# GLU epilogue on the vector engine: where the adaLN gate is multiplied in, and the link counts that go with it

A Trainium2 kernel in raw Bass, reviewed for correctness before it was run.

## The reference

~~~python
import math
import jax, jax.numpy as jnp
from jax import lax
import numpy as np
D_MODEL = 2048
BATCH = 1
SEQ = 256
DEPTH = 2
N_MIXERS = 2
N_S5 = (DEPTH + 1) // 2
N_DSA = DEPTH // 2
S5_GROUP = 16
S5_GROUPS = D_MODEL // S5_GROUP
S5_STATE = 64
DT_MIN = 0.001
DT_MAX = 0.1
N_HEADS = 16
HEAD_DIM = D_MODEL // N_HEADS
IDX_HEADS = 16
IDX_DIM = 64
TOPK_MAX = 256
Q_BLOCK = 128
ROPE_THETA = 10000.0
DSA_IN = 3 * D_MODEL + IDX_HEADS * IDX_DIM + IDX_HEADS + IDX_DIM
D_FF = ((8 * D_MODEL // 3 + 255) // 256) * 256
ALPHA = (2.0 * DEPTH) ** 0.25
BETA = (8.0 * DEPTH) ** -0.25
LN_EPS = 1e-5
kernel_name = "hybrid_s5_dsa_deepnorm_adaln"
def layer_norm(x, g, b):
    xf = x.astype(jnp.float32)
    mu = jnp.mean(xf, axis=-1, keepdims=True)
    var = jnp.mean(jnp.square(xf - mu), axis=-1, keepdims=True)
    y = (xf - mu) * lax.rsqrt(var + LN_EPS)
    return (y * g.astype(jnp.float32) + b.astype(jnp.float32)).astype(x.dtype)
def rope_tables(positions, dim):
    inv = 1.0 / (ROPE_THETA ** (jnp.arange(0, dim, 2, dtype=jnp.float32) / dim))
    ang = positions.astype(jnp.float32)[..., None] * inv
    return jnp.cos(ang), jnp.sin(ang)
def apply_rope(x, cos, sin):
    half = x.shape[-1] // 2
    xf = x.astype(jnp.float32)
    x1, x2 = xf[..., :half], xf[..., half:]
    cs, sn = cos[:, :, None, :], sin[:, :, None, :]
    return jnp.concatenate([x1 * cs - x2 * sn, x2 * cs + x1 * sn], axis=-1).astype(x.dtype)
def s5_mixer(h, in_w, a_re, a_im, log_dt, b_re, b_im, c_re, c_im, d_skip, glu_w, glu_b):
    Bsz, L, D = h.shape
    f32 = jnp.float32
    u = h @ in_w
    ug = u.reshape(Bsz, L, S5_GROUPS, S5_GROUP).astype(f32).astype(jnp.complex64)
    lam = lax.complex(a_re.astype(f32), a_im.astype(f32))
    dt = jnp.exp(log_dt.astype(f32))[:, None]
    lam_bar = jnp.exp(lam * dt)
    bmat = lax.complex(b_re.astype(f32), b_im.astype(f32))
    b_bar = ((lam_bar - 1.0) / lam)[..., None] * bmat
    bu = jnp.einsum('gnp,blgp->lbgn', b_bar, ug)
    a_seq = jnp.broadcast_to(lam_bar, (L,) + lam_bar.shape)
    def combine(left, right):
        a_l, b_l = left
        a_r, b_r = right
        return a_r * a_l, a_r[:, None] * b_l + b_r
    _, states = lax.associative_scan(combine, (a_seq, bu), axis=0)
    cmat = lax.complex(c_re.astype(f32), c_im.astype(f32))
    y = jnp.real(jnp.einsum('gpn,lbgn->blgp', cmat, states)).reshape(Bsz, L, D)
    y = y + d_skip.astype(f32) * u.astype(f32)
    g = jax.nn.gelu(y).astype(h.dtype)
    z = g @ glu_w + glu_b
    val, gate = jnp.split(z, 2, axis=-1)
    return val * jax.nn.sigmoid(gate)
def dsa_mixer(h, cos_h, sin_h, cos_i, sin_i, in_w, out_w):
    Bsz, L, D = h.shape
    f32 = jnp.float32
    k_top = min(TOPK_MAX, L // 4)
    proj = h @ in_w
    q, k, v, qi, wi, ki = jnp.split(
        proj, [D, 2 * D, 3 * D, 3 * D + IDX_HEADS * IDX_DIM, 3 * D + IDX_HEADS * IDX_DIM + IDX_HEADS], axis=-1)
    q = apply_rope(q.reshape(Bsz, L, N_HEADS, HEAD_DIM), cos_h, sin_h)
    k = apply_rope(k.reshape(Bsz, L, N_HEADS, HEAD_DIM), cos_h, sin_h)
    v = v.reshape(Bsz, L, N_HEADS, HEAD_DIM)
    qi = apply_rope(qi.reshape(Bsz, L, IDX_HEADS, IDX_DIM), cos_i, sin_i)
    ki = apply_rope(ki[:, :, None, :], cos_i, sin_i)[:, :, 0, :]
    wi = wi * (IDX_HEADS ** -0.5)
    key_pos = jnp.arange(L)
    gather = jax.vmap(lambda arr, idx: arr[idx])
    def block(i):
        start = i * Q_BLOCK
        qb = lax.dynamic_slice_in_dim(q, start, Q_BLOCK, axis=1)
        qib = lax.dynamic_slice_in_dim(qi, start, Q_BLOCK, axis=1)
        wib = lax.dynamic_slice_in_dim(wi, start, Q_BLOCK, axis=1)
        qpos = start + jnp.arange(Q_BLOCK)
        causal = key_pos[None, :] <= qpos[:, None]
        s_idx = jnp.einsum('bqhd,bsd->bqhs', qib, ki, preferred_element_type=f32) * (IDX_DIM ** -0.5)
        score = jnp.einsum('bqh,bqhs->bqs', wib.astype(f32), jax.nn.relu(s_idx))
        score = jnp.where(causal[None], score, -jnp.inf)
        _, sel = lax.top_k(score, k_top)
        valid = sel <= qpos[None, :, None]
        kg = gather(k, sel)
        vg = gather(v, sel)
        logits = jnp.einsum('bqhd,bqkhd->bhqk', qb, kg, preferred_element_type=f32) * (HEAD_DIM ** -0.5)
        logits = jnp.where(valid[:, None], logits, -jnp.inf)
        p = jax.nn.softmax(logits, axis=-1).astype(v.dtype)
        ob = jnp.einsum('bhqk,bqkhd->bqhd', p, vg)
        return ob.reshape(Bsz, Q_BLOCK, D)
    out = lax.map(block, jnp.arange(L // Q_BLOCK))
    out = jnp.transpose(out, (1, 0, 2, 3)).reshape(Bsz, L, D)
    return out @ out_w
def swiglu(h, w_in, w_out):
    g, u = jnp.split(h @ w_in, 2, axis=-1)
    return (jax.nn.silu(g) * u) @ w_out
def setup_inputs(seed: int = 0) -> dict:
    key = jax.random.key(seed)
    ks = jax.random.split(key, 24)
    f32 = jnp.float32
    D = D_MODEL
    def nrm(k, shape, scale):
        return jax.random.normal(k, shape, f32) * scale
    x = nrm(ks[0], (BATCH, SEQ, D), 1.0)
    c = nrm(ks[1], (BATCH, D), 1.0)
    positions = (jax.random.randint(ks[2], (BATCH, 1), 0, 4096) + jnp.arange(SEQ)[None, :]).astype(jnp.int32)
    ada_w = nrm(ks[3], (DEPTH, D, 6 * D), 0.1 * D ** -0.5)
    ada_b = nrm(ks[4], (DEPTH, 6 * D), 0.01)
    ln_g = 1.0 + nrm(ks[5], (DEPTH, 2, D), 0.02)
    ln_b = nrm(ks[6], (DEPTH, 2, D), 0.02)
    s5_in_w = nrm(ks[7], (N_S5, D, D), D ** -0.5)
    n_idx = jnp.arange(S5_STATE, dtype=f32)
    s5_a_re = -0.5 * jnp.exp(nrm(ks[8], (N_S5, S5_GROUPS, S5_STATE), 0.05))
    s5_a_im = math.pi * n_idx + nrm(ks[9], (N_S5, S5_GROUPS, S5_STATE), 0.05)
    s5_log_dt = jax.random.uniform(ks[10], (N_S5, S5_GROUPS), f32, math.log(DT_MIN), math.log(DT_MAX))
    s5_b_re = nrm(ks[11], (N_S5, S5_GROUPS, S5_STATE, S5_GROUP), (2 * S5_GROUP) ** -0.5)
    s5_b_im = nrm(ks[12], (N_S5, S5_GROUPS, S5_STATE, S5_GROUP), (2 * S5_GROUP) ** -0.5)
    s5_c_re = nrm(ks[13], (N_S5, S5_GROUPS, S5_GROUP, S5_STATE), S5_STATE ** -0.5)
    s5_c_im = nrm(ks[14], (N_S5, S5_GROUPS, S5_GROUP, S5_STATE), S5_STATE ** -0.5)
    s5_d = nrm(ks[15], (N_S5, D), 1.0)
    s5_glu_w = nrm(ks[16], (N_S5, D, 2 * D), D ** -0.5)
    s5_glu_w = s5_glu_w.at[:, :, :D].multiply(BETA)
    s5_glu_b = nrm(ks[17], (N_S5, 2 * D), 0.01)
    dsa_in_w = nrm(ks[18], (N_DSA, D, DSA_IN), D ** -0.5)
    dsa_out_w = nrm(ks[19], (N_DSA, D, D), BETA * D ** -0.5)
    ffn_w_in = nrm(ks[20], (DEPTH, D, 2 * D_FF), D ** -0.5)
    ffn_w_out = nrm(ks[21], (DEPTH, D_FF, D), BETA * D_FF ** -0.5)
    return {"x": x, "c": c, "positions": positions, "ada_w": ada_w, "ada_b": ada_b,
            "ln_g": ln_g, "ln_b": ln_b, "s5_in_w": s5_in_w, "s5_a_re": s5_a_re, "s5_a_im": s5_a_im,
            "s5_log_dt": s5_log_dt, "s5_b_re": s5_b_re, "s5_b_im": s5_b_im, "s5_c_re": s5_c_re,
            "s5_c_im": s5_c_im, "s5_d": s5_d, "s5_glu_w": s5_glu_w, "s5_glu_b": s5_glu_b,
            "dsa_in_w": dsa_in_w, "dsa_out_w": dsa_out_w, "ffn_w_in": ffn_w_in, "ffn_w_out": ffn_w_out}
def reference(x, c, positions, ada_w, ada_b, ln_g, ln_b, s5_in_w, s5_a_re, s5_a_im, s5_log_dt,
              s5_b_re, s5_b_im, s5_c_re, s5_c_im, s5_d, s5_glu_w, s5_glu_b, dsa_in_w, dsa_out_w,
              ffn_w_in, ffn_w_out):
    cos_h, sin_h = rope_tables(positions, HEAD_DIM)
    cos_i, sin_i = rope_tables(positions, IDX_DIM)
    c_act = jax.nn.silu(c)
    for i in range(DEPTH):
        mod = c_act @ ada_w[i] + ada_b[i]
        sh1, sc1, g1, sh2, sc2, g2 = [m[:, None, :] for m in jnp.split(mod, 6, axis=-1)]
        h = x * (1.0 + sc1) + sh1
        j = i // N_MIXERS
        if i % N_MIXERS == 0:
            y = s5_mixer(h, s5_in_w[j], s5_a_re[j], s5_a_im[j], s5_log_dt[j], s5_b_re[j], s5_b_im[j],
                         s5_c_re[j], s5_c_im[j], s5_d[j], s5_glu_w[j], s5_glu_b[j])
        else:
            y = dsa_mixer(h, cos_h, sin_h, cos_i, sin_i, dsa_in_w[j], dsa_out_w[j])
        x = layer_norm(ALPHA * x + (1.0 + g1) * y, ln_g[i, 0], ln_b[i, 0])
        h = x * (1.0 + sc2) + sh2
        x = layer_norm(ALPHA * x + (1.0 + g2) * swiglu(h, ffn_w_in[i], ffn_w_out[i]), ln_g[i, 1], ln_b[i, 1])
    return x
_drawn_inputs = setup_inputs
def setup_inputs(seed=0):
    import zlib
    import numpy as np
    out = dict(_drawn_inputs(seed))
    spreads = {}
    factors = {'ada_b': 4.95,
     's5_a_re': 64.0,
     's5_a_im': 36.584,
     's5_log_dt': 37.856,
     's5_b_re': 48.496,
     's5_b_im': 51.208,
     's5_c_re': 49.584,
     's5_c_im': 49.576,
     's5_glu_b': 8.0}
    for name, (base, spread) in spreads.items():
        noise = np.random.default_rng([zlib.crc32(name.encode()), seed]).standard_normal(out[name].shape)
        drawn = base * np.exp(spread * noise) if base else spread * noise
        out[name] = __import__('jax').numpy.asarray(drawn.astype(out[name].dtype))
    for name, factor in factors.items():
        out[name] = (out[name] * factor).astype(out[name].dtype)
    return out
~~~

## The kernel before

This version passed the check below.

Parts that the change does not touch are left out, as marked.

~~~python
from contextlib import ExitStack
import numpy as np
import concourse.bass as bass
from concourse import mybir
F32 = mybir.dt.float32
F32R = mybir.dt.float32r
I32 = mybir.dt.int32
ALU = mybir.AluOpType
ACT = mybir.ActivationFunctionType
AXX = mybir.AxisListType.X
ds = bass.ds
P = 128
SEQ = 256
TOK = SEQ // P
D = 2048
KT = D // P
DEPTH = 2
HEADS = 16
HD = D // HEADS
IDX_HEADS = 16
IDX_DIM = 64
TOPK = min(256, SEQ // 4)
D_FF = 5632
GROUPS = 128
GSIZE = 16
STATE = 64
ALPHA = (2.0 * DEPTH) ** 0.25
LN_EPS = 1e-5
ROPE_THETA = 10000.0
NB = 512
UK = 2
RING = 4
CW = 1024
STAGE = 2 * D // CW
COLS = 2 * STAGE
AW = 512
AU = D // P
LAPS = AU // RING
SHARED = 2
COL_PE = SHARED * LAPS
COL_DVE = STAGE * AU - COL_PE
ARING = 8
G = D // AW
STREAM = [(0, 0, 2 * D, 0, None), (G, 0, 5 * D, 1, None), (2 * G, 1, 2 * D, 0, None),
          (3 * G, 1, 0, None, 4 * KT), (5 * G, 1, 3 * D, None, 6 * KT), (7 * G, 1, 5 * D, 1, None)]
STREAMED = 8 * G
TC = 64
PAIRS = GROUPS // 2
TWO_PI = 6.283185307179586
# ... lines 50 to 52 left out
ROUND = 12582912.0
MASKED = -3.0e38
TAKEN = -3.3e38
UNSEEN = 1.0e30
# ... lines 57 to 65 left out
def build(nc, x, c, positions, ada_w, ada_b, ln_g, ln_b, s5_in_w, s5_a_re, s5_a_im, s5_log_dt, s5_b_re, s5_b_im,
          s5_c_re, s5_c_im, s5_d, s5_glu_w, s5_glu_b, dsa_in_w, dsa_out_w, ffn_w_in, ffn_w_out, consts, out):
    ctx = ExitStack()
    with ctx:
        K = 1024
        MAP = {}
# ... lines 72 to 82 left out
        ctx.enter_context(nc.sbuf_tensor("slab", [P, top[0] // 4], F32))
# ... lines 84 to 182 left out
        PS = [ctx.enter_context(nc.psum_tensor("psA", [P, TOK, NB], F32)),
              ctx.enter_context(nc.psum_tensor("psB", [P, TOK, NB], F32))]
        T = ctx.enter_context(nc.psum_tensor("psT", [P, 2, NB], F32))
        M = ctx.enter_context(nc.psum_tensor("psM", [P, 2, NB], F32))
        def sem(name):
            return ctx.enter_context(nc.semaphore(name))
# ... lines 189 to 216 left out
        class Run:
            def __init__(self, kind, n, w, col, row=0, units=KT // UK, layer=0, part=0, ada=(), before=None):
                self.kind, self.n, self.w, self.row, self.units = kind, n, w, row, units
                self.col = col
# ... lines 221 to 269 left out
        UNITS, TURNS, NORMS = unit, turn, norms
        AHEAD = RING - 1
# ... lines 272 to 307 left out
        def _(sp):
# ... lines 309 to 324 left out
            def ada_unit(first, k, layer, col):
                if not (isinstance(first, int) and first + k < ARING):
                    sp.wait_ge(ada_used, first + (k - ARING + 1))
                sp.dma_start(ada_raw[:, k % ARING], ada_w[layer, k * P:(k + 1) * P, ds(col, AW)]
                             ).then_inc(ada_landed[k % ARING], 16)
            def col_unit(ring, k, layer, col):
                sp.dma_start(col_raw[ring][:, k % RING], ada_w[layer, k * P:(k + 1) * P, ds(col, CW)]
                             ).then_inc(col_landed[k % RING], 16)
            def first_col_unit(m, k):
# ... lines 334 to 340 left out
            def w_unit(r, n, s, k, col):
                row = r.row + k * UK * P
                sp.dma_start(w_raw[:, n % RING, :, 0:r.width],
                             r.w[row:row + UK * P, ds(col, r.width)].rearrange("(k p) n -> p k n", p=P)
                             ).then_inc(w_landed[n % RING], 16)
            for k in range(AU):
# ... lines 347 to 361 left out
            for r in runs:
                if r is runs[0]:
                    sp.wait_ge(col_used, COL_PE)
                    sp.wait_ge(col_summed, COL_DVE)
                if r is glu:
                    sp.wait_ge(w_lo_ready, glu.unit)
                    layer, c0 = column_source(STAGE)
                    with sp.Fori(STAGE, 2 * STAGE) as m:
# ... lines 370 to 373 left out
                for i, q, q_first in iterations(sp, r):
# ... lines 375 to 380 left out
                    for n in range(r.per):
                        s, k = divmod(n, r.units)
                        first = isinstance(i, int) and i == 0 and n < RING
                        early = r is glu and n == r.units - 1
                        if first and r is glu:
                            sp.wait_ge(col_used, COL_PE + STAGE * AU + (n - RING + 1))
                        elif not (first and r is runs[0]) and not (r is glu and n == r.units):
                            sp.wait_ge(w_lo_ready, u + (n - RING + 1 + early))
                        if not (first and r is runs[0]):
                            w_unit(r, n, s, k, col[s])
                        if q is not None:
                            if r is glu and n == 1:
                                sp.wait_ge(s5_done, SEQ // TC)
                            for k in ada_at(n, r.per):
# ... lines 395 to 401 left out
        def _(pool):
# ... lines 403 to 411 left out
            def load_brow(q, q_first):
                chunk0, layer, c0, gate, _ = streamed(q_first)
                if gate is None:
                    return
                if not (isinstance(q, int) and q == 0):
                    pool.wait_ge(chunk_stored, q)
                pool.dma_start(brow[:], ada_b[layer:layer + 1, ds(q * AW + (c0 - chunk0 * AW), AW)].to_broadcast([P, AW])
                               ).then_inc(brow_landed, 16)
            def load_rows(norm, chunk):
# ... lines 421 to 424 left out
                for which, src in ((0, ln_g), (1, ln_b)):
                    pool.dma_start(lnrow[:, chunk % 2, which],
                                   src[norm // 2, norm % 2:norm % 2 + 1, chunk * NB:(chunk + 1) * NB].to_broadcast([P, NB])
                                   ).then_inc(rows_landed[chunk % 2], 16)
            for r in runs:
                if r.before == "ln":
                    if r.norm == 0:
                        pool.wait_ge(ps_free[1], glu.use[1] + glu.n)
                    if r.norm == 2:
                        pool.wait_ge(idx_full, TOK * IDX_HEADS)
                    for chunk in range(4):
                        load_rows(r.norm, chunk)
                if r is glu:
                    pool.wait_ge(s5_done, SEQ // TC)
                if r is attn_out:
# ... lines 440 to 442 left out
                    nc.gpsimd.affine_select(out=causal[:], in_=causal[:], compare_op=ALU.is_ge, fill=0.0, base=0,
                                            pattern=[[P, TOK], [-1, SEQ]], channel_multiplier=1).then_inc(constants, 1)
                if not r.ada and r.kind != "glu":
                    continue
                if r is s5_in:
                    pool.wait_ge(col_added, STAGE)
                for i, q, q_first in iterations(pool, r):
                    if r.kind == "glu":
                        pool.wait_ge(ps_free[1], r.use[1] + i)
                        for which, c0 in ((0, D), (1, 0)):
                            pool.dma_start(glub[:, which], s5_glu_b[0:1, ds(i * NB + c0, NB)].to_broadcast([P, NB])).then_inc(glub_landed, 16)
                    if q is not None:
                        load_brow(q, q_first)
# ... lines 456 to 458 left out
        def _(act):
# ... lines 460 to 482 left out
            def make_h(r):
                act.wait_ge(scale_ready, r.h0 // 4 + 1)
                for g in range(4):
                    act.wait_ge(T_full, r.hturn + g + 1)
                    if g >= 2:
                        act.wait_ge(h_ready, r.h0 + g - 1)
                    h32 = stg[g % 2][:].rearrange("p a (b t) -> p (a b) t", t=SEQ)
                    for j in range(4):
                        k = 4 * g + j
# ... lines 492 to 506 left out
            def s5():
# ... lines 508 to 521 left out
                for ch in range(SEQ // TC):
                    b = ch % 2
                    if ch == 0:
                        act.wait_ge(w_used, glu.unit)
                        act.wait_ge(chunk_stored, 2)
                    if ch >= 2:
# ... lines 528 to 551 left out
            def attention():
# ... lines 553 to 563 left out
                for a in range(TOK * HEADS + 2):
                    if a < TOK * HEADS:
                        N = (a // HEADS + 1) * P
# ... lines 567 to 571 left out
                    if 1 <= a <= TOK * HEADS:
                        b = a - 1
                        N = (b // HEADS + 1) * P
# ... lines 575 to 582 left out
            def finish(r, i, s):
                if r.kind in ("u", "v") or (r.kind == "ff" and s == 0):
                    act.wait_ge(w_used, product(r, i, s))
                if r.kind == "u":
                    nc.scalar.activation(stg[s][:], PS[s][:], ACT.Copy).then_inc(ps_free[s], 1)
                if r.kind == "ff" and s == 0:
                    act.wait_ge(ps_free[1], r.use[1] + i)
                    nc.scalar.activation(stg[0][:], PS[0][:], ACT.Silu).then_inc(ps_free[0], 1)
                if r.kind == "glu" and s == 0:
                    act.wait_ge(ps_free[0], r.use[0] + i + 1)
                    nc.scalar.activation(stg[0][:], stg[0][:], ACT.Sigmoid).then_inc(sigmoid_done, 1)
                if r.kind == "v":
                    nc.scalar.activation(v[:, :, cols(i, s)], PS[s][:], ACT.Copy).then_inc(ps_free[s], 1)
            def turned(r, i, s):
                if r.kind == "u":
                    read_T(r, i, s, uT[:, ds(i * 8 + s * 4, 4)])
                if r.kind == "rope":
                    read_T(r, i, s, qkT[:, ds(i * 8 + s * 4, 4)])
                if r.kind == "idx":
                    if s == 0:
                        act.wait_ge(row_used, 4 * (NORMS - 1))
                    read_T(r, i, s, qiT[:, 4 * s:4 * s + 4])
                if r.kind == "ff" and s == 1:
                    read_T(r, i, 0, aT_hi[:, ds(i * 4, 4)], hi=True)
                if r.kind == "ki" and s == 0:
                    read_T(r, i, 0, kiT[:])
            for r in runs:
# ... lines 610 to 617 left out
                if r is runs[0]:
                    act.wait_ge(dve_prep, 4)
                if r is runs[0] or r is glu:
                    for n in range(AHEAD):
                        hi_unit(r.unit, n)
                if r.before in ("x", "ln"):
                    make_h(r)
                for i, q, q_first in iterations(act, r):
# ... lines 626 to 628 left out
                    for n in range(r.per):
                        if n == 0 and last:
                            finish(*last, last[0].blocks - 1)
                        if r.blocks == 2 and n == r.units:
                            finish(r, i, 0)
                        if not (stop and n + AHEAD >= r.per):
                            hi_unit(u, n + AHEAD)
                        if n == 3 and last:
                            turned(*last, last[0].blocks - 1)
                        if r.blocks == 2 and n == r.units + 3:
                            turned(r, i, 0)
                if closes(r):
# ... lines 641 to 644 left out
        def _(vec):
            V = nc.vector
# ... lines 647 to 665 left out
            def store_chunk(q, q_first):
                chunk0, _, _, gate, column = streamed(q_first)
                vec.wait_ge(chunk_summed, q + 1)
                if gate is not None:
                    vec.wait_ge(brow_landed, (q - not_gates(q_first) + 1) * 16)
                    V.scalar_tensor_tensor(out=grow[:, ds((q - chunk0) * AW + gate * D, AW)], in0=M[:, 1], scalar=1.0,
                                           in1=brow[:], op0=ALU.add, op1=ALU.add).then_inc(chunk_stored, 1)
                else:
                    c = ds((q - chunk0) * (AW // P) + column, AW // P)
                    V.tensor_tensor(modcol[:, c], modcol[:, c], M[:, 1, 0:AW // P], ALU.add).then_inc(chunk_stored, 1)
            def col_unit(m, k):
# ... lines 677 to 707 left out
            link(V.tensor_scalar(turns[:], turns[:], -ROUND, None, ALU.add))
            for part in (C1, C2, C3):
                link(V.scalar_tensor_tensor(out=ang[:], in0=turns[:], scalar=-part, in1=ang[:], op0=ALU.mult, op1=ALU.add))
            LIM = 3.1415925
            link(V.tensor_scalar(turns[:], ang[:], LIM, -LIM, ALU.min, ALU.max))
# ... lines 713 to 737 left out
            vec.wait_ge(b_landed, 32)
            wide = [coef[ri][:].unsqueeze(2).to_broadcast([P, STATE, GSIZE]) for ri in range(2)]
            V.tensor_tensor(Btmp[0][:], Bnat[0][:], wide[0], ALU.mult)
            link(V.tensor_tensor(Btmp[1][:], Bnat[1][:], wide[1], ALU.mult))
# ... lines 742 to 781 left out
            def make_scale(r):
                at_ = (2 * r.layer + (r.kind == "ff")) * 2 * KT
                shift, scale = modcol[:, at_:at_ + KT], modcol[:, at_ + KT:at_ + 2 * KT]
                if r.before == "x":
# ... lines 786 to 799 left out
            def normalise(g):
                for t in range(TOK):
                    ins = V.tensor_scalar(xz[:, t, g * NB:(g + 1) * NB], xz[:, t, g * NB:(g + 1) * NB], mv[:, t, 0:1],
                                          rstd[:, t, 1:2], ALU.subtract, ALU.mult)
                return ins
            def make_h(r):
                if r.before == "ln":
                    moments(r.norm)
                make_scale(r)
                for g in range(5):
                    if g < 4 and r.before == "ln":
                        normalise(g).then_inc(xn_ready, 1)
                    if g >= 1:
                        vec.wait_ge(h_hi, r.h0 + g)
                        V.tensor_tensor(hT_lo[:, 4 * g - 4:4 * g].rearrange("p a t -> p (a t)"),
                                        stg[(g - 1) % 2][:].rearrange("p a t -> p (a t)"),
                                        hT_hi[:, 4 * g - 4:4 * g].rearrange("p a t -> p (a t)").bitcast(F32), ALU.subtract
                                        ).then_inc(h_ready, 1)
            def affine(norm, chunk, scale, last=None):
                vec.wait_ge(rows_landed[chunk % 2], 32 * (2 * norm + chunk // 2 + 1))
                part = xz[:, :, chunk * NB:(chunk + 1) * NB]
                gain, bias = (lnrow[:, chunk % 2, w].unsqueeze(1).to_broadcast([P, TOK, NB]) for w in range(2))
                V.scalar_tensor_tensor(out=part, in0=part, scalar=scale, in1=gain, op0=ALU.mult, op1=ALU.mult
                                       ).then_inc(gained, 1)
                vec.wait_ge(gained, 4 * norm + chunk + 1)
                V.scalar_tensor_tensor(out=part, in0=bias, scalar=scale, in1=part, op0=ALU.mult, op1=ALU.add
                                       ).then_inc(row_used if last is None else last, 1)
            def s5():
                n = 0
                def post(ch):
                    vec.wait_ge(y_full, ch + 1)
                    if ch >= 1:
                        vec.wait_ge(g_ready, ch)
                    link(V.tensor_tensor(y_in[:], uT[:, :, ch * TC:(ch + 1) * TC], dcol[:].unsqueeze(2).to_broadcast([P, KT, TC]), ALU.mult))
                    V.tensor_tensor(y_in[:].rearrange("p k t -> p (k t)"), y_in[:].rearrange("p k t -> p (k t)"),
                                    T[:].rearrange("p a n -> p (a n)"), ALU.add).then_inc(y_ready, 1)
# ... lines 836 to 839 left out
                for ch in range(SEQ // TC):
                    b = ch % 2
                    vec.wait_ge(bu_read, KT * (ch + 1))
                    for t in range(TC):
                        for half in range(2):
# ... lines 845 to 847 left out
                            s = carry[:, :, g] if t == 0 else st[b][:, t - 1, :, g]
                            V.tensor_tensor(prod[:, :, :, g], s.unsqueeze(1).to_broadcast([P, 2, 2, 32]), lam4[:, :, :, g],
                                            ALU.mult).then_inc(rec, 1)
                        for half in range(2):
# ... lines 852 to 858 left out
                        n += 6
                        if ch >= 1 and t == 24:
                            post(ch - 1)
                        if ch >= 1 and t == 36:
                            gelu_lo(ch - 1)
                    vec.wait_ge(rec, n)
                    V.tensor_copy(carry[:], st[b][:, TC - 1]).then_inc(states_ready, 1)
                    vec.wait_ge(states_ready, ch + 1)
                post(SEQ // TC - 1)
                vec.wait_ge(rows_turned, 1)
                for s in range(2):
                    c = slice((STAGE + 2 * s) * (CW // P), (STAGE + 2 * s + 2) * (CW // P))
                    part = modcol[:, c].rearrange("p (a b) -> p a b", a=2)
                    ins = V.tensor_tensor(part, part, PS[s][:, :, 0:CW // P], ALU.add)
                link(ins)
                gelu_lo(SEQ // TC - 1)
            def rope(r, i, s, heads, half, table):
                vec.wait_ge(w_used, product(r, i, s))
                vec.wait_ge(T_full, r.turn + i * r.turns + (s - 1 if s else -1) if r.kind != "ki" else r.turn)
                vec.wait_ge(rope_ready, r.roped + i * r.blocks + s)
                c0 = IDX_HEADS if r.kind == "ki" else 0
                wide = heads * 2 * half
                for t in range(TOK):
                    at0 = t * half + (0 if table == "h" else 2 * (HD // 2))
                    shape = [P, heads, 2, half]
                    cosb, sinb = (w[:, at0:at0 + half].unsqueeze(1).unsqueeze(1).to_broadcast(shape) for w in (cos_t, sin_t))
                    src = PS[s][:, t, c0:c0 + wide].rearrange("p (h x d) -> p h x d", x=2, d=half)
                    dst = stg[s][:, t, 0:wide].rearrange("p (h x d) -> p h x d", x=2, d=half)
                    other = rt[:, 0:wide].rearrange("p (h x d) -> p h x d", x=2, d=half)
                    V.tensor_tensor(dst, src, cosb, ALU.mult)
                    link(V.tensor_tensor(other, src, sinb, ALU.mult))
                    if t == TOK - 1 and r.kind != "ki":
                        vec.sem_inc(ps_free[s], 1)
                    V.tensor_tensor(dst[:, :, 0], dst[:, :, 0], other[:, :, 1], ALU.subtract)
                    ins = V.tensor_tensor(dst[:, :, 1], dst[:, :, 1], other[:, :, 0], ALU.add)
                    if t < TOK - 1:
                        link(ins)
                return ins
            def links(r):
                return {"u": (0, 0), "v": (0, 0), "ff": (0, 0), "z": (2, 2) if r.part == 2 else (1, 1), "glu": (0, 4),
                        "rope": (3, 3), "idx": (3, 3), "ki": (0, 4)}[r.kind]
            def attention():
                vec.wait_ge(constants, 7)
                vec.wait_ge(T_full, attn_out.turn)
                link(V.tensor_scalar(off[:], causal[:], -MASKED, MASKED, ALU.mult, ALU.add))
                n = 0
                for t in range(TOK):
                    N = (t + 1) * P
                    for h in range(IDX_HEADS):
                        vec.wait_ge(idx_relu, n + 1)
                        if h == 0:
                            V.tensor_scalar(score[:, 0, 0:N], relu[:, n % 2, 0:N], wic[:, t, 0:1], None, ALU.mult
                                            ).then_inc(idx_read, 1)
                        else:
                            vec.wait_ge(idx_read, n)
                            V.scalar_tensor_tensor(out=score[:, 0, 0:N], in0=relu[:, n % 2, 0:N], scalar=wic[:, t, h:h + 1],
                                                   in1=score[:, 0, 0:N], op0=ALU.mult, op1=ALU.add).then_inc(idx_read, 1)
                        n += 1
                    vec.wait_ge(idx_read, n)
                    link(V.tensor_tensor(score[:, 1, 0:N], score[:, 0, 0:N], causal[:, t, 0:N], ALU.mult))
                    link(V.tensor_tensor(score[:, 0, 0:N], score[:, 1, 0:N], off[:, t, 0:N], ALU.add))
                    for k in range(TOPK // 8):
                        a, b = k % 2, 1 - k % 2
                        link(V.max(best[:], score[:, a, 0:N]))
                        link(V.match_replace(score[:, b, 0:N], best[:], score[:, a, 0:N], TAKEN))
                    a = TOPK // 8 % 2
                    link(V.tensor_scalar(score[:, 1 - a, 0:N], score[:, a, 0:N], (MASKED + TAKEN) / 2, None, ALU.is_le))
                    link(V.tensor_tensor(score[:, a, 0:N], score[:, 1 - a, 0:N], causal[:, t, 0:N], ALU.mult))
                    link(V.tensor_scalar(selb[:, t, 0:N], score[:, a, 0:N], -1.0, UNSEEN, ALU.add, ALU.mult))
                A = TOK * HEADS
                def o_lo(g):
                    t, h = divmod(4 * g, HEADS)
                    vec.wait_ge(o_hi, g + 1)
                    V.tensor_tensor(hT_lo[:, h:h + 4, t * P:(t + 1) * P], M[:, g % 2].rearrange("p (h t) -> p h t", t=P),
                                    hT_hi[:, h:h + 4, t * P:(t + 1) * P].bitcast(F32), ALU.subtract).then_inc(o_ready, 1)
                for a in range(A + 1):
                    if a < A:
                        t = a // HEADS
                        N = (t + 1) * P
                        vec.wait_ge(lg_full, a + 1)
                        if a >= 2:
                            vec.wait_ge(exp_done, a - 1)
                        link(V.scalar_tensor_tensor(out=logit[:, a % 2, 0:N], in0=PS[a % 2][:, a // 2 % 2, 0:N], scalar=HD ** -0.5,
                                                    in1=selb[:, t, 0:N], op0=ALU.mult, op1=ALU.add))
                        link(V.reduce_max(soft[:, a % 4, 0:1], logit[:, a % 2, 0:N], AXX))
                        V.tensor_scalar(soft[:, a % 4, 1:2], soft[:, a % 4, 0:1], -1.0, None, ALU.mult).then_inc(lg_ready, 1)
                    if a >= 1:
                        b = a - 1
                        N = (b // HEADS + 1) * P
                        vec.wait_ge(exp_done, b + 1)
                        link(V.reciprocal(soft[:, b % 4, 3:4], soft[:, b % 4, 2:3]))
                        V.tensor_scalar(prob[:, b % 2, 0:N], prob[:, b % 2, 0:N], soft[:, b % 4, 3:4], None, ALU.mult
                                        ).then_inc(p_ready, 1)
                    if a % 4 == 3 and a >= 7:
                        o_lo(a // 4 - 1)
                o_lo(A // 4 - 1)
            def chain_at(r, i, s):
                chain[0] = r.chain + i * sum(links(r)) + s * links(r)[0]
            def finish(r, i, s):
                full = r.use[s] + i + 1
                if r.kind == "z":
                    vec.wait_ge(w_used, product(r, i, s))
                    c = cols(i, s)
                    gate = 0 if r is attn_out else D
                    g = grow[:, ds(gate + i * (2 * NB) + s * NB, NB)].unsqueeze(1).to_broadcast([P, TOK, NB])
                    V.tensor_tensor(stg[s][:], PS[s][:], g, ALU.mult).then_inc(ps_free[s], 1)
                    vec.wait_ge(ps_free[s], full)
                    link(V.tensor_tensor(xz[:, :, c], xz[:, :, c], stg[s][:], ALU.add))
                    if r.part == 2:
                        for t in range(TOK):
                            ins = V.bn_stats(stats[:, t, ds(i * 2 + s, 1)].rearrange("p a b -> p (a b)"), xz[:, t, c])
                        link(ins)
                if r.kind == "glu":
                    vec.wait_ge(w_used, product(r, i, s))
                    if s == 0:
                        vec.wait_ge(glub_landed, i * 32 + 32)
                    V.tensor_tensor(stg[s][:], PS[s][:], glub[:, s].unsqueeze(1).to_broadcast([P, TOK, NB]), ALU.add
                                    ).then_inc(ps_free[s], 1)
                if r.kind == "glu" and s == 1:
                    vec.wait_ge(ps_free[1], full)
                    vec.wait_ge(sigmoid_done, i + 1)
                    link(V.tensor_tensor(stg[1][:], stg[0][:], stg[1][:], ALU.mult))
                    c = ds(i * NB, NB)
                    g = grow[:, c].unsqueeze(1).to_broadcast([P, TOK, NB])
                    link(V.tensor_tensor(stg[1][:], stg[1][:], g, ALU.mult))
                    link(V.tensor_tensor(xz[:, :, c], xz[:, :, c], stg[1][:], ALU.add))
                    for t in range(TOK):
                        ins = V.bn_stats(stats[:, t, ds(i, 1)].rearrange("p a b -> p (a b)"), xz[:, t, c])
                    link(ins)
                if r.kind == "ff" and s == 1:
                    vec.wait_ge(ps_free[0], r.use[0] + i + 1)
                    vec.wait_ge(w_used, product(r, i, 1))
                    V.tensor_tensor(stg[1][:], stg[0][:], PS[1][:], ALU.mult).then_inc(ps_free[1], 1)
                if r.kind in ("rope", "idx"):
                    heads, half, table = (4, 64, "h") if r.kind == "rope" else (8, 32, "i")
                    rope(r, i, s, heads, half, table).then_inc(rope_ready, 1)
                if r.kind == "ki":
                    link(rope(r, i, 0, 1, 32, "i"))
                    V.tensor_copy(stg[0][:, :, 64:128], stg[0][:, :, 0:64]).then_inc(rope_ready, 1)
                    V.tensor_scalar(wic[:], PS[0][:, :, 0:IDX_HEADS], IDX_HEADS ** -0.5, None, ALU.mult
                                    ).then_inc(ps_free[0], 1)
            def turned(r, i, s):
                if r.kind == "ff" and s == 1:
                    vec.wait_ge(T_hi, r.aT0 + i + 1)
                    V.tensor_tensor(aT_lo[:, ds(i * 4, 4)].rearrange("p a t -> p (a t)"), T[:].rearrange("p a t -> p (a t)"),
                                    aT_hi[:, ds(i * 4, 4)].rearrange("p a t -> p (a t)").bitcast(F32), ALU.subtract
                                    ).then_inc(T_free, 1)
            for r in runs:
                if r.before == "s5":
                    s5()
                elif r.before == "attention":
                    attention()
                if r is runs[0] or r is glu:
                    for n in range(AHEAD):
                        lo_unit(r.unit, n)
                if r.before in ("x", "ln"):
                    make_h(r)
                if r.before == "x":
                    vec.wait_ge(T_full, r.hturn + 4)
                    link(V.tensor_scalar(xz[:].rearrange("p a d -> p (a d)"), xz[:].rearrange("p a d -> p (a d)"), ALPHA,
                                         None, ALU.mult))
                before = runs[runs.index(r) - 1]
                r.chain = chain[0] if r.before else before.chain + before.n * sum(links(before))
                for i, q, q_first in iterations(vec, r):
                    u = r.unit + i * r.per
                    stop = isinstance(i, int) and i == r.n - 1 and (r is runs[0] or r is runs[-1])
                    last = closing(r, i)
                    for n in range(r.per):
                        if n == 0 and last:
                            chain_at(*last, 1)
                            finish(*last, last[0].blocks - 1)
                        if r.blocks == 2 and n == r.units:
                            chain_at(r, i, 0)
                            finish(r, i, 0)
                        if not (stop and n + AHEAD >= r.per):
                            lo_unit(u, n + AHEAD)
                        if r.before == "ln" and isinstance(i, int) and i == 0 and n in (3, 6, 9, 12):
                            affine(r.norm, n // 3 - 1, ALPHA)
                        if q is not None:
                            for kk in ada_at(n, r.per):
                                ada_unit(q, kk)
                            if n == r.per - 1:
                                store_chunk(q, q_first)
                        if n == 3 and last:
                            turned(*last, last[0].blocks - 1)
                if closes(r):
                    chain_at(r, r.n - 1, 1)
                    finish(r, r.n - 1, r.blocks - 1)
                    turned(r, r.n - 1, r.blocks - 1)
            moments(NORMS)
            for chunk in range(4):
                link(normalise(chunk))
                affine(NORMS, chunk, 1.0, last=out_ready)
        @block.tensor
        def _(pe):
            MM = nc.tensor.matmul
            def turn_T(full, wait, src):
                for sem_, value in wait:
                    pe.wait_ge(sem_, value)
                if not (isinstance(full, int) and full == 1):
                    pe.wait_ge(T_free, full - 1)
                for t in range(TOK):
                    for j in range(4):
                        ins = nc.tensor.transpose(T[:, j // 2, (j % 2) * SEQ + t * P:(j % 2) * SEQ + (t + 1) * P],
                                                  src(t, j), ident[:])
                ins.then_inc(T_full, 1)
            def sum_chunk(q, q_first):
                pe.wait_ge(ada_used, (q + 1) * AU)
                if not (isinstance(q, int) and q == 0):
                    pe.wait_ge(chunk_stored, q)
                if streamed(q_first)[3] is not None:
                    ins = MM(M[:, 1], ones[:], ada_acc[:], start=True, stop=True)
                else:
                    for j in range(AW // P):
                        ins = MM(M[:, 1, j:j + 1], ada_acc[:, j * P:(j + 1) * P], ones[:, 0:1], start=True, stop=True)
                ins.then_inc(chunk_summed, 1)
            def col_product(m, j, unit, by, stop):
                return MM(M[:, 0, m * (CW // P) + j:m * (CW // P) + j + 1], unit[:, j * P:(j + 1) * P], by,
                          start=False, stop=stop)
            def col_units(m, first, end):
                for k in range(first + RING - 1, end, RING):
                    pe.wait_ge(col_landed[k % RING], m * (16 * AU // RING) + 16 * (k // RING + 1))
                    for j in range(CW // P):
                        ins = col_product(m, j, col_raw[0][:, k % RING], csil[:, k:k + 1], False)
                    ins.then_inc(col_used, 1)
# ... lines 1084 to 1171 left out
            def attention():
# ... lines 1173 to 1176 left out
                for t in range(TOK):
                    N = (t + 1) * P
# ... lines 1179 to 1185 left out
                A = TOK * HEADS
                pe.wait_ge(idx_relu, n)
                pe.wait_ge(chunk_stored, attn_out_chunks)
                def logits(a):
                    t, h = divmod(a, HEADS)
                    N = (t + 1) * P
# ... lines 1192 to 1222 left out
            def turn(r, i, s):
                if r.kind in ("u", "rope", "idx"):
                    ready = (ps_free[s], r.use[s] + i + 1) if r.kind == "u" else (rope_ready, r.roped + i * 2 + (s + 1))
                    turn_T(r.turn + i * r.turns + (s + 1), [ready], lambda t, j: stg[s][:, t, j * P:(j + 1) * P])
                if r.kind == "ff" and s == 1:
                    turn_T(r.turn + i + 1, [(ps_free[1], r.use[1] + i + 1)], lambda t, j: stg[1][:, t, j * P:(j + 1) * P])
                if r.kind == "ki":
                    pe.wait_ge(rope_ready, r.roped + 1)
                    pe.wait_ge(T_free, r.turn)
                    for t in range(TOK):
                        ins = nc.tensor.transpose(T[:, 0, t * P:(t + 1) * P], stg[0][:, t, 0:P], ident[:])
                    ins.then_inc(T_full, 1)
            pe.wait_ge(act_prep, 21)
            for r in runs:
# ... lines 1237 to 1243 left out
                for i, q, q_first in iterations(pe, r):
                    u = r.unit + i * r.per
                    last = closing(r, i)
                    for n in range(r.per):
                        s, k = divmod(n, r.units)
                        if n == 3 and last:
                            turn(*last, last[0].blocks - 1)
# ... lines 1251 to 1260 left out
                        else:
                            if r.kind == "glu":
                                pe.wait_ge(s5_done, SEQ // TC)
                            elif r.before == "attention":
# ... lines 1265 to 1268 left out
                        for t in range(TOK):
                            for kk in range(UK):
                                kt = k * UK + kk
                                tok = slice(t * P, (t + 1) * P)
                                for m, (a_, b_) in enumerate(((hi, w_hi), (hi, w_lo), (lo, w_hi))):
                                    ins = MM(PS[s][:, t, 0:r.width], a_[:, kt, tok], b_[:, n % RING, kk, 0:r.width],
                                             start=kt == 0 and m == 0,
                                             stop=k == r.units - 1 and kk == UK - 1 and m == 2)
                        ins.then_inc(w_used, 1)
                        if q is not None and n == r.per - 3:
                            sum_chunk(q, q_first)
                if closes(r):
                    turn(r, r.n - 1, r.blocks - 1)
                if r.kind == "ff":
                    ff_turn = r.turn
_INS = ["x", "c", "positions", "ada_w", "ada_b", "ln_g", "ln_b", "s5_in_w", "s5_a_re", "s5_a_im", "s5_log_dt", "s5_b_re",
        "s5_b_im", "s5_c_re", "s5_c_im", "s5_d", "s5_glu_w", "s5_glu_b", "dsa_in_w", "dsa_out_w", "ffn_w_in", "ffn_w_out"]
def kernel(**inputs):
# ... lines 1287 to 1290 left out
    for name in _INS:
        a = np.ascontiguousarray(inputs[name])
        arrays[f"in_{name}"] = a
        args.append(nc.dram_tensor(f"in_{name}", a.shape, mybir.dt.from_np(a.dtype), kind="ExternalInput").ap())
    arrays["in_consts"] = shape_constants()
    args.append(nc.dram_tensor("in_consts", (P, 98), F32, kind="ExternalInput").ap())
    args.append(nc.dram_tensor("out", (1, SEQ, D), F32, kind="ExternalOutput").ap())
    build(nc, *args)
    r = run_bass_kernel_spmd(nc, [arrays], core_ids=[0])
    return r.results[0]["out"]
~~~

## The change

The GLU run's closing step on the vector engine forms sigmoid(gate) times value, times the adaLN gate row, and adds the result to the residual. The change folds the gate row into the sigmoid half as soon as that half is ready, two units into the second block, while the tensor engine is still accumulating the value half. The closing step then has one multiply fewer on its serial path. The per-iteration link budget is split from (0, 4) to (1, 3) so that the chain semaphore's targets stay exact.

~~~diff
--- before.py
+++ after.py
@@ -894,9 +894,9 @@
                     if t < TOK - 1:
                         link(ins)
                 return ins
             def links(r):
-                return {"u": (0, 0), "v": (0, 0), "ff": (0, 0), "z": (2, 2) if r.part == 2 else (1, 1), "glu": (0, 4),
+                return {"u": (0, 0), "v": (0, 0), "ff": (0, 0), "z": (2, 2) if r.part == 2 else (1, 1), "glu": (1, 3),
                         "rope": (3, 3), "idx": (3, 3), "ki": (0, 4)}[r.kind]
             def attention():
                 vec.wait_ge(constants, 7)
                 vec.wait_ge(T_full, attn_out.turn)
@@ -975,13 +975,10 @@
                     V.tensor_tensor(stg[s][:], PS[s][:], glub[:, s].unsqueeze(1).to_broadcast([P, TOK, NB]), ALU.add
                                     ).then_inc(ps_free[s], 1)
                 if r.kind == "glu" and s == 1:
                     vec.wait_ge(ps_free[1], full)
-                    vec.wait_ge(sigmoid_done, i + 1)
                     link(V.tensor_tensor(stg[1][:], stg[0][:], stg[1][:], ALU.mult))
                     c = ds(i * NB, NB)
-                    g = grow[:, c].unsqueeze(1).to_broadcast([P, TOK, NB])
-                    link(V.tensor_tensor(stg[1][:], stg[1][:], g, ALU.mult))
                     link(V.tensor_tensor(xz[:, :, c], xz[:, :, c], stg[1][:], ALU.add))
                     for t in range(TOK):
                         ins = V.bn_stats(stats[:, t, ds(i, 1)].rearrange("p a b -> p (a b)"), xz[:, t, c])
                     link(ins)
@@ -1040,8 +1037,13 @@
                             if n == r.per - 1:
                                 store_chunk(q, q_first)
                         if n == 3 and last:
                             turned(*last, last[0].blocks - 1)
+                        if r.kind == "glu" and n == r.units + 2:
+                            vec.wait_ge(sigmoid_done, i + 1)
+                            chain_at(r, i, 0)
+                            g = grow[:, ds(i * NB, NB)].unsqueeze(1).to_broadcast([P, TOK, NB])
+                            link(V.tensor_tensor(stg[0][:], stg[0][:], g, ALU.mult))
                 if closes(r):
                     chain_at(r, r.n - 1, 1)
                     finish(r, r.n - 1, r.blocks - 1)
                     turned(r, r.n - 1, r.blocks - 1)
~~~

## The check

The check is the build for the chip, then a run in the instruction-level simulator with its race detector on. The run must end, and the outputs must be finite and agree with the reference within bounds. The ways it can end:

A. it passes
B. a data race: two accesses to the same memory (SBUF, PSUM or DRAM) that nothing orders, a PSUM bank conflict among them
C. a semaphore race: a wait that different increments can meet, or an increment or clear that is not ordered with a wait and can change what the wait sees
D. deadlock or hang: instructions wait on each other for ever, whether the build finds the cycle, the simulator stops, or the run times out
E. NaN or inf turns up in an output or on the way
F. wrong values: finite, but they differ from the reference by more than the check allows
G. a read of memory that was never written or still holds another tile's data, or an access out of bounds
H. the build refuses the kernel: no space, an operand or instruction that the hardware rules do not allow, or a check of the builder such as low-precision accumulation
I. the chip stops the program with an error

## The review, before the run

**Chain semaphore.** `finish` for s == 1 now links three times: the multiply by `stg[0]`, the add into `xz`, and `bn_stats`. The new site links once, so (1, 3) matches and the sum stays 4.
- After `finish(r, i-1, 1)` the count is `r.chain + 4i`.
- The new `chain_at(r, i, 0)` restates `r.chain + 4i`, and its link makes 4i + 1.
- The next `chain_at(*last, 1)` gives `r.chain + 4i + 1`, and its three links reach 4(i + 1).
- `finish(r, i, 0)` for glu has no link, so the `chain_at(r, i, 0)` at `n == r.units` spends nothing.
- The run closes at `chain_at(r, r.n - 1, 1)` plus 3, which is `r.chain + 4n`. `moments` therefore starts from a true value.

**`stg[0]`.** Each trip has these accesses:
- The vector engine writes the biased gate with `.then_inc(ps_free[s], 1)`.
- The scalar engine waits `ps_free[0]` at `use + i + 1`, applies Sigmoid in place and increments `sigmoid_done`.
- The vector engine waits `sigmoid_done >= i + 1`, multiplies in place and links.
- The vector engine reads it in the next trip's n == 0 (or at the close) and links.

Removing the `sigmoid_done` wait from `finish` is safe, because the same engine has already passed it at n == 10 of that trip. The next write of `stg[0]`, at n == 8 of the following trip, comes after the linked read. The glu kind does nothing in `turned` or in the tensor engine's `turn`, so nothing else touches the buffer in between.

**Deadlock.** `units` is 8 and `per` is 16, so n == 10 exists in every trip. The scalar engine issues the sigmoid at its n == 8, and that needs only the vector engine's n == 8 `ps_free[0]` increment. Before the new wait the vector engine has already run `lo_unit(u, 13)`. That unit's high half is issued by the scalar engine at its n == 10, after the sigmoid. The new wait closes no cycle.

**`grow` (least trusted).** The gate read moves from trip i + 1 to the middle of trip i, so chunk i must already be stored and visible then. The s5_in run has two trips and stores chunks 0 and 1, which agrees with `act.wait_ge(chunk_stored, 2)` in `s5`. Glu trip i then stores chunk 2 + i at n == 15. The `iterations` body is not shown. However, the `s5_done` wait at n == 1 under `q is not None` makes sense only if streaming starts in glu's first trip. Columns `i * NB` correspond to chunk i, because AW equals NB.
- Trip 0 reads chunk 0 and trip 1 reads chunk 1, both from s5_in.
- Trip 2 reads chunk 2, stored in trip 0.
- Trip 3 reads chunk 3, stored in trip 1.

Same-engine visibility comes transitively. `store_chunk(i + 1)` waits `chunk_summed >= i + 2`, and the tensor engine reaches that only after `pe.wait_ge(chunk_stored, i + 1)`, which covers chunk i. That call precedes trip i's read for every i; for i = 0 it is in s5_in's second trip. Later overwrites of `grow[0:D]` start at chunk 8, after glu. Stores during glu touch columns 2 + i or the second half, never column block i.

**`stg[1]`, `xz`, `stats`, `glub`.** The `ps_free[1]` wait and the links remain. The pool engine's reload of `glub` is keyed on `ps_free[1]`, whose increments are unchanged. No new PSUM access appears, since the moved multiply reads and writes SBUF only.

**Shapes and build.** The operands are [P, TOK, NB], as before, with the same `unsqueeze`/`to_broadcast` form, and all start at partition 0. `ds(i * NB, NB)` with a loop variable is used elsewhere. It may cost one more offset register. The local name `g` shadows nothing visible.

**Numerics.** (sigmoid·gate)·value replaces (sigmoid·value)·gate, which differs by fp32 rounding only. No range problem arises. A near-tie in the later top-k could flip, but it was equally exposed before.

Chances: A 92%, B 3%, C 1%, D 1%, E 0.3%, F 1.7%, G 0.3%, H 0.6%, I 0.1%.
Forecast: A.

## The result

The version passed the check.

## Which parts matter

Each of these was run through the same check:

- the change without its part at lines 898 to 898 (from `return {"u": (0, 0), "v": (0, 0), "ff": (0, 0), "z": (2, 2) if r.part `) of the kernel before: failed with a data race ("RaceCondition: Single-core race (core 0) / READ(stgB_69) without proper synchronization with prior op WRITE(stgB_69) which is DVE instruction #1799, but this READ is only synchronized with DVE instructions through #1798. / Prior Instruction I-10561 : DVE TensorTensor wait:S[psB_free]>=3 out=[dt.float32@stgB_69_set:[[1024, 128], [1, 1024]]] in=[dt.float32@stgA_68_set:[[1024, 128], [1, 1024]], dt.float32@stgB_69_set:[[1024, 128], [1, 1024]]] op=AluOpType.mult  update:S[dve]++1")
- the change without its part at lines 979 to 983 (from `vec.wait_ge(sigmoid_done, i + 1)`) of the kernel before: failed with a data race ("RaceCondition: Single-core race (core 0) / READ(stgB_69) without proper synchronization with prior op WRITE(stgB_69) which is DVE instruction #1840, but this READ is only synchronized with DVE instructions through #1839. / Prior Instruction I-10677 : DVE TensorTensor wait:S[sigmoid_done]>=R[DVE_DVE_iterations_fori_10660_i_snap_10663] out=[dt.float32@stgB_69_set:[[1024, 128], [1, 1024]]] in=[dt.float32@stgA_68_set:[[1024, 128], [1, 1024]], dt.float32@stgB_69_set:[[1024, 128], [1, 1024]]] op=AluOpType.mult  update:S[dve]++1")
- the change without its part at lines 1044 to 1044 (from `if closes(r):`) of the kernel before: deadlocked ("DeadlockException: Deadlock detected! / simulate(): machine quiescent with 8 timeline(s) still parked — deadlock: /   core 0 I-10560: parked on SemWait { wait: SyncWait { sync_type: semaphore, id: 148, ant_name: Some("dve"), wait_mode: sem_ge_imm, wait_value: Some(34), wait_reg: None }, receive_overhead_ns: 7 }")

## Why

The change moves one chained multiply from the closing step to the middle of the trip. Four things have to stay right: the chain counts, the ownership of `stg[0]`, the `grow` row, and the product itself.

**Chain counts.** `chain_at` does not read the semaphore. It restates a computed base, `r.chain + i * sum(links(r)) + s * links(r)[0]`, so the table must match the links actually issued.
- With (1, 3), the new site starts at 4i and its link takes the count to 4i + 1.
- The closing step starts at 4i + 1, and its three links reach 4i + 4.

The three runs with a part left out each break this balance.

- **Table left at (0, 4).** In the first closing the base is 0, but the count already stands at 1. The `stg[0]`·`stg[1]` multiply raises it to 2, while its link asks only for 1. The following add reads `stg[1]` unordered. The tool reports exactly such a read of `stgB_69`, "only synchronized with DVE instructions through #1798" where the write is #1799.
- **Old wait and second multiply kept in `finish`.** Each trip now issues five links against a budget of four. The first closing is still exact, ending at 5. The next trip's base is 4, and its new link takes the count to 6. That trip's closing starts from base 5; its first multiply makes 7 and waits for 6. The next multiply reads `stg[1]` unordered. The reported prior instruction is the multiply that waits on `sigmoid_done`, one instruction past what is synchronized.
- **New block left out.** Only three links are issued per trip, yet the closing base still counts a fourth. In code order, the missing increment belongs at `n == r.units + 2`, before the closing. The waiter is the vector engine after the closing's first multiply: the count is 1 and the wait asks for 2. The next increments are later on the same engine, behind the waiter, so the engine waits for itself. The tool shows the wait on `dve` at 34, which fits if `r.chain` is 32; the lines that would confirm that value are not shown.

**`stg[0]`.** The scalar engine's in-place Sigmoid increments `sigmoid_done`, and `vec.wait_ge(sigmoid_done, i + 1)` now stands before the new multiply. The later closing runs on the same engine, so it needs no second wait. Without this wait at the new site, no printed line would order the multiply after the Sigmoid; `lo_unit`, which the vector engine runs in between and whose body is not shown, may give such an order (not run).

The closing's read of `stg[0]` after the new multiply is ordered by the new link. It is also ordered by `vec.wait_ge(ps_free[1], full)`, because that increment comes from a later vector instruction. This may be why the second run reports `stgB_69` although its new link also waits one short.

**`grow`.** Trip i reads block i. By the review's count, chunks 0 and 1 come from the earlier run, and chunk 2 + i is stored at the end of glu trip i. The store of chunk i + 1 waits `chunk_summed`, and the tensor engine gets there only after `pe.wait_ge(chunk_stored, q)` with q = i + 1. That puts chunk i's write before the read. The full version passed with the race detector on. No run shown isolates this path, and the body of `iterations` is not shown.

**Product.** The gate is applied once, to the sigmoid half instead of to the product. Keeping the old multiply as well would apply it twice, and leaving the new block out would drop it. The two runs stopped on a race and a deadlock, so neither shows a value error.

**Not settled.** The evidence does not show whether the new site's own link wait is needed, or only its increment. It also does not show whether the repeated `chain_at(r, i, 0)` there is needed: no visible line between `n == r.units` and that site changes the chain.

## On a chip

The chain waits matter on silicon too: the Trainium skill's page "VectorE: DVE Perf Modes" reports that on trn2 a Vector instruction can read stale data just written by the previous one when no semaphore stands between them. Nothing shown runs this version on a chip, so its timing and its numerical agreement there stay open.

## The review in hindsight

The forecast was right. The deciding step was the count under "Chain semaphore": the new link "makes 4i + 1" and the closing's "three links reach 4(i + 1)". The three runs with a part left out all broke exactly that balance: the target one too low, the count running ahead by the second trip, and a target one too high.

Tracing the `sigmoid_done` wait to n == 10 of the same trip also closed the question of removing it from `finish`. The deadlock check, with `lo_unit(u, 13)` issued before the wait and the Sigmoid at the scalar engine's n == 8, holds as written.

The review gave least trust to `grow`. Its argument there is sound on the visible lines, but it leans on `iterations`, as it said. None of the runs shown isolates `grow`; they all break the counts kept in the link table. The review did not say what a wrong entry there would do: a race if the target is low, a hang if it is high.

One omission is small. The review named the link as the order between the new multiply and the closing's read of `stg[0]`. The `ps_free[1]` wait gives that order as well.

## What to carry to other kernels

When an instruction with a counted increment moves between two sites, and the targets are computed from a hand-kept table, recount every site over at least two trips. A target one too low can let a read pass its writer, and a target one too high makes the engine wait for its own later increment; the runs above show both. A surplus increment per trip can leave the first trip exact and race only from the second on, so checking one trip is not enough.
